# A change to a kernel

A Trainium2 kernel in Tile. Each change is traced through the code before it is run; then its result is given, and at the end why.

## The inputs

From the reference program:

~~~python
D_MODEL = 1024
BATCH = 1
SEQ = 256
DEPTH = 2
HEAD_DIM = 64
SWA_HEADS = 8
SWA_KV_HEADS = 2
SWA_WINDOW = 128
SWA_BLOCK = SWA_WINDOW
RWKV_HEADS = 8
RWKV_DIM = RWKV_HEADS * HEAD_DIM
RWKV_W_LORA = 64
RWKV_A_LORA = 64
RWKV_G_LORA = 128
RWKV_GN_EPS = 64e-5
NSA_HEADS = 16
NSA_KV_HEADS = 4
CMP_LEN = 32
CMP_STRIDE = 16
CMP_HIDDEN = 256
SEL_LEN = 64
N_SEL = 8
NSA_WINDOW = 256
NSA_QBLOCK = 64
N_BRANCH = 3
D_FF = 2816
CONV_WIDTH = 3
NORM_EPS = 1e-6
N_EVEN = (DEPTH + 1) // 2
N_ODD = DEPTH // 2
SWA_Q_COLS = SWA_HEADS * HEAD_DIM
SWA_KV_COLS = SWA_KV_HEADS * HEAD_DIM
SWA_COLS = SWA_Q_COLS + 2 * SWA_KV_COLS
RWKV_SPLITS = (RWKV_DIM, RWKV_DIM, RWKV_DIM, RWKV_W_LORA, RWKV_A_LORA, RWKV_G_LORA)
RWKV_COLS = sum(RWKV_SPLITS)
HY_COLS = SWA_COLS + RWKV_COLS
HY_OUT = SWA_Q_COLS + RWKV_DIM
NSA_KV_COLS = NSA_KV_HEADS * HEAD_DIM
NSA_SPLITS = (NSA_HEADS * HEAD_DIM,) + (NSA_KV_COLS,) * 6 + (NSA_HEADS * N_BRANCH,)
NSA_COLS = sum(NSA_SPLITS)
N_MIXERS = 2
def setup_inputs(seed=0):
    out = dict(first_inputs(seed))
    for name, value in second_inputs(seed + 1).items():
        if name != "x":
            out[name + "_2"] = value
    return out
def setup_inputs(seed=0):
    import zlib
    import numpy as np
    out = dict(_drawn_inputs(seed))
    spreads = {}
    factors = {'swa_sinks': 2.867,
     'rwkv_ln_b': 5.994,
     'nsa_cmp_pos_k': 8.0,
     'ffn_conv_b': 6.701,
     'b_mod_2': 2.996,
     'ssd_conv_b_2': 8.0,
     'ssd_d_2': 8.0,
     'ssd_norm_g_2': 4.263,
     'mla_q_norm_g_2': 8.0,
     'mla_kv_norm_g_2': 8.0,
     'mla_w_uq_2': 2.71,
     'mla_q_head_g_2': 8.0,
     'mla_k_head_g_2': 8.0}
    for name, (base, spread) in spreads.items():
        noise = np.random.default_rng([zlib.crc32(name.encode()), seed]).standard_normal(out[name].shape)
        drawn = base * np.exp(spread * noise) if base else spread * noise
        out[name] = jnp.asarray(drawn.astype(out[name].dtype))
    for name, factor in factors.items():
        out[name] = (out[name] * factor).astype(out[name].dtype)
    return out
~~~

## The kernel

This version passes the check below. Parts that the changes do not touch are left out, as marked.

~~~python
import math
from contextlib import ExitStack
import numpy as np
import concourse.bass as bass
import concourse.tile as tile
from concourse import mybir
F32 = mybir.dt.float32
F32R = mybir.dt.float32r
I32 = mybir.dt.int32
AF = mybir.ActivationFunctionType
ALU = mybir.AluOpType
AX = mybir.AxisListType
PSUM = bass.MemoryType.PSUM
D_MODEL = 1024
T = 256
NC8 = 8
D_FF = 2816
EPS = 1e-6
NEG = -1.0e30
NRAW, NHL, K4, RW = 3, 2, 13, 10
class CB:
    def __init__(self):
        self.parts, self.off, self.n = [], {}, 0
    def add(self, name, a):
        a = np.asarray(a, np.float32).reshape(128, -1)
        self.off[name] = (self.n, a.shape[1])
        self.parts.append(a)
        self.n += a.shape[1]
# ... lines 29 to 33 left out
    same = (p // 64) == (j // 64)
# ... lines 35 to 71 left out
class Net:
    def __init__(self, ctx, tc, ins):
        self.tc = tc
        self.nc = tc.nc
        self.ins = ins
        self.cp = ctx.enter_context(tc.tile_pool(name="const", bufs=1))
        self.wp = ctx.enter_context(tc.tile_pool(name="weights", bufs=1))
        self.ap = ctx.enter_context(tc.tile_pool(name="acts", bufs=1))
        self.pp = ctx.enter_context(tc.tile_pool(name="psum", bufs=1, space=PSUM))
        self.dp = ctx.enter_context(tc.tile_pool(name="scratch", bufs=1, space=bass.MemoryType.DRAM))
        self.n = 0
        self.cols = {}
        self.consts()
    def uid(self, s):
        self.n += 1
        return f"{s}_{self.n}"
    def mm_ps(self):
        return self.pp.tile([128, 512], F32, name=self.uid("mm"), tag="mm", bufs=4)
    def acc_ps(self):
        return self.pp.tile([128, 512], F32, name=self.uid("ac"), tag="acc", bufs=4)
    def t(self, shape, name, dt=F32):
        n = int(np.prod(shape[1:]))
        tag, bufs = next((f"t{m}", b) for m, b in ((16, 24), (64, 12), (128, 8), (256, 12), (257, 2)) if n <= m)
        if n > 128 and n <= 256:
            tag = "k1"
        return self.ap.tile(list(shape), dt, name=self.uid(name), tag=tag, bufs=bufs)
    def k1(self, shape=(128, 256), dt=F32):
        return self.ap.tile(list(shape), dt, name=self.uid("k1"), tag="k1", bufs=12)
    def k2(self, shape=(128, 512)):
        return self.ap.tile(list(shape), F32, name=self.uid("k2"), tag="k2", bufs=5)
    def k4(self, shape=(128, 1024), dt=F32):
        return self.ap.tile(list(shape), dt, name=self.uid("k4"), tag="k4", bufs=K4)
    def rw(self, shape=(128, 1024)):
        return self.ap.tile(list(shape), F32, name=self.uid("rw"), tag="rw", bufs=RW)
    def consts(self):
        nc = self.nc
        cb = make_consts()
        self.cb = cb
        ct = self.cp.tile([128, cb.n], F32, name="constt")
        nc.sync.dma_start(ct, self.ins["const"])
        self.const = lambda n: ct[:, cb.off[n][0]:cb.off[n][0] + cb.off[n][1]]
        self.ident = self.const("ident")
        self.ones = self.cp.tile([128, 128], F32, name="ones")
        nc.vector.memset(self.ones, 1.0)
        self.mhalf = self.cp.tile([128, 64], F32, name="mhalf")
        nc.gpsimd.memset(self.mhalf, -0.5)
        self.hsel = []
        for h in range(2):
            s = self.cp.tile([128, 128], F32, name=f"hsel{h}")
            nc.vector.memset(s, 0.0)
            hs = slice(h * 64, h * 64 + 64)
            nc.vector.tensor_copy(s[hs, h * 64:h * 64 + 64], self.const("istk")[hs])
            self.hsel.append(s)
        self.sinks = self.cp.tile([128, 8], F32, name="sinks")
        if "swa_sinks" in self.ins:
            nc.sync.dma_start(self.sinks, self.ins["swa_sinks"].to_broadcast([128, 8]))
    def load_cols(self, items):
# ... lines 129 to 143 left out
        for name, ap, n in items:
            self.cols[name] = self.cp.tile([128, n], F32, name="col_" + name)
# ... lines 146 to 153 left out
    def weights(self, parts, n, shape, eng=None):
        nc = self.nc
        raw = self.wp.tile([128, n], F32, name=self.uid("raw"), tag="raw", bufs=NRAW)
        rv = shape(raw)
        for view, ap in parts:
            nc.sync.dma_start(view(rv), ap)
        hi = self.wp.tile([128, n], F32R, name=self.uid("hi"), tag="hi", bufs=NHL)
        lo = self.wp.tile([128, n], F32R, name=self.uid("lo"), tag="lo", bufs=NHL)
# ... lines 162 to 166 left out
        return shape(hi), shape(lo)
    def wchunk(self, W, k0, nk, c0, nc_):
        ap = W[k0 * 128:(k0 + nk) * 128, c0:c0 + nc_].rearrange("(k p) c -> p k c", p=128)
        return self.weights([(lambda v: v, ap)], nk * nc_, lambda x: x.rearrange("p (k c) -> p k c", k=nk))
    def mm3(self, out, wh, wl, ah, al, start, stop, **kw):
        nc = self.nc
        nc.tensor.matmul(out, wh, ah, start=start, stop=False, **kw)
        nc.tensor.matmul(out, wh, al, start=False, stop=False, **kw)
        nc.tensor.matmul(out, wl, ah, start=False, stop=stop, **kw)
    def split(self, src, hi, lo, eng="pool"):
        nc = self.nc
        nc.scalar.copy(hi, src)
        (nc.gpsimd if eng == "pool" else nc.vector).tensor_sub(lo, src, hi.bitcast(F32))
    def hl(self, n):
        m = max(1, n // 4)
        per = n // m
        if per == 2:
            a = self.k4([128, 2, 2, 256], F32R)
            return [a[:, 0, j] for j in range(2)], [a[:, 1, j] for j in range(2)]
        out = []
        for _ in range(2):
            ts_ = [self.k4([128, per, 256], F32R) for _ in range(m)]
            out.append([ts_[j // per][:, j % per] for j in range(n)])
        return out
    def rstd_bc(self, srcs, D=1024, eps=EPS):
        nc = self.nc
        acc = self.k1()
        for i, s in enumerate(srcs):
            if i == 0:
                nc.scalar.activation(acc, s, AF.Square)
            else:
                sq = self.k1()
                nc.scalar.activation(sq, s, AF.Square)
                nc.vector.tensor_add(acc, acc, sq)
        ps = self.mm_ps()
        for tt in range(2):
            nc.tensor.matmul(ps[:, tt * 128:(tt + 1) * 128], acc[:, tt * 128:(tt + 1) * 128], self.ones,
                             start=True, stop=True)
        v = self.t([128, 2], "rs2")
        nc.vector.tensor_scalar(v, ps[:, 0:256:128], 1.0 / D, eps, op0=ALU.mult, op1=ALU.add)
        r = self.t([128, 2], "rs2b")
        nc.gpsimd.tensor_tensor(r, v, self.mhalf[:, :2], op=ALU.pow)
        bc = self.mm_ps()
        for tt in range(2):
            nc.tensor.matmul(bc[:, tt * 128:(tt + 1) * 128], r[:, tt:tt + 1].to_broadcast([128, 128]), self.ident,
                             start=True, stop=True)
        rb = self.k1()
        nc.scalar.copy(rb, bc[:, :256])
        return rb
    def prenorm(self, x, g, tag="h"):
        nc = self.nc
        rb = self.rstd_bc([x[:, c, :] for c in range(8)])
        hh, hl = self.hl(8)
        for c in range(8):
            h = self.k1()
            nc.vector.scalar_tensor_tensor(h, x[:, c, :], g[:, c:c + 1], rb, op0=ALU.mult, op1=ALU.mult)
            self.split(h, hh[c], hl[c], "pool" if c % 2 else "dve")
        return hh, hl
    def postnorm_add(self, x, srcs, g):
        nc = self.nc
        rb = self.rstd_bc(srcs)
        for c in range(8):
            m = self.k1()
            nc.vector.scalar_tensor_tensor(m, srcs[c], g[:, c:c + 1], rb, op0=ALU.mult, op1=ALU.mult)
            (nc.gpsimd if c % 2 else nc.vector).tensor_add(x[:, c, :], x[:, c, :], m)
    def ffn(self, hh, hl, Wa, Wb, Wd, elem):
        nc = self.nc
        acc = [self.acc_ps() for _ in range(4)]
        nfc = D_FF // 128
        ng = nfc // 2
        ups = {}
        def up(g):
            ga = self.wchunk(Wa, 0, 8, g * 256, 256)
            gb = self.wchunk(Wb, 0, 8, g * 256, 256)
            ah, al = self.hl(2)
            for j in range(2):
                ps = []
                for (wh, wl) in (ga, gb):
                    p = self.mm_ps()
                    for k in range(8):
                        c = slice(j * 128, (j + 1) * 128)
                        self.mm3(p[:, :256], wh[:, k, c], wl[:, k, c], hh[k], hl[k], k == 0, k == 7)
                    ps.append(p)
                o = self.k1()
                elem(2 * g + j, ps[0][:, :256], ps[1][:, :256], o)
                self.split(o, ah[j], al[j], "pool")
            ups[g] = (ah, al)
        def down(g, last=False):
            wh, wl = self.wchunk(Wd, g * 2, 2, 0, 1024)
            ah, al = ups.pop(g)
            order = [(j, m) for m in range(8) for j in range(2)] if last else [(j, m) for j in range(2) for m in range(8)]
            for j, m in order:
                c = slice(m * 128, (m + 1) * 128)
                first = g == 0 and j == 0
                self.mm3(acc[m // 2][:, (m % 2) * 256:(m % 2) * 256 + 256], wh[:, j, c], wl[:, j, c],
                         ah[j], al[j], first and m % 2 == 0, g == ng - 1 and j == 1,
                         skip_group_check=True)
        for g in range(ng):
            up(g)
            if g:
                down(g - 1)
        down(ng - 1, True)
        return [acc[m // 2][:, (m % 2) * 256:(m % 2) * 256 + 256] for m in range(8)]
    def conv_ffn(self, x, layer):
        nc, ins = self.nc, self.ins
        cw = [self.cols[f"convw{layer}{i}"] for i in range(3)]
        cb = self.cols[f"convb{layer}"]
        hh, hl = self.prenorm(x, self.cols["ffn_pre"][:, layer * 8:layer * 8 + 8])
        W = ins["ffn_w_up"][layer]
        def elem(j, pa, pb, o):
            c = self.k1()
            nc.scalar.activation(c, pa, AF.Identity, bias=cb[:, j:j + 1], scale=cw[2][:, j:j + 1])
            nc.vector.scalar_tensor_tensor(c[:, 2:], pa[:, :254], cw[0][:, j:j + 1], c[:, 2:], op0=ALU.mult, op1=ALU.add)
            nc.vector.scalar_tensor_tensor(c[:, 1:], pa[:, :255], cw[1][:, j:j + 1], c[:, 1:], op0=ALU.mult, op1=ALU.add)
            gl = self.k1()
            nc.scalar.activation(gl, c, AF.Gelu_apprx_tanh)
            nc.vector.tensor_mul(o, gl, pb)
        m = self.ffn(hh, hl, W[:, :D_FF], W[:, D_FF:], ins["ffn_w_down"][layer], elem)
        self.postnorm_add(x, m, self.cols["ffn_post"][:, layer * 8:layer * 8 + 8])
    def load_x(self, src):
        nc = self.nc
        x = self.ap.tile([128, 8, 256], F32, name="xres", tag="xres", bufs=1)
        for tt in range(2):
            st = self.k4()
            nc.sync.dma_start(st, src[tt * 128:(tt + 1) * 128, :])
            for q in range(2):
                ps = self.mm_ps()
                for c in range(4):
                    nc.tensor.transpose(ps[:, c * 128:(c + 1) * 128], st[:, (q * 4 + c) * 128:(q * 4 + c + 1) * 128], self.ident)
                nc.scalar.copy(x[:, q * 4:q * 4 + 4, tt * 128:(tt + 1) * 128], ps.rearrange("p (c t) -> p c t", c=4))
        return x
    def store_x(self, x, dst):
        nc = self.nc
        for tt in range(2):
            st = self.k4()
            for q in range(2):
                ps = self.mm_ps()
                for c in range(4):
                    nc.tensor.transpose(ps[:, c * 128:(c + 1) * 128], x[:, q * 4 + c, tt * 128:(tt + 1) * 128], self.ident)
                nc.scalar.copy(st[:, q * 512:(q + 1) * 512], ps)
            nc.sync.dma_start(dst[tt * 128:(tt + 1) * 128, :], st)
    def all_cols(self):
        ins = self.ins
        f = lambda nm, r: ins[nm].rearrange(r + " -> (" + r + ")")
        it = [("mix_pre", f("mix_pre_g", "l d"), 16), ("mu", f("rwkv_mu", "l d"), 14)]
        for nm in ("w0", "a0", "k_k", "k_a", "ln_g", "ln_b"):
            it.append((nm, f("rwkv_" + nm, "l d"), 4))
        it.append(("r_k", f("rwkv_r_k", "l h d"), 4))
        for nm in ("mix_post", "ffn_pre", "ffn_post"):
            it.append((nm, f(nm + "_g", "l d"), 16))
        for l in range(2):
            it += [(f"convw{l}{i}", ins["ffn_conv_w"][l, i], 22) for i in range(3)]
            it.append((f"convb{l}", ins["ffn_conv_b"][l], 22))
        it.append(("norm_g", f("norm_g_2", "l s d"), 48))
        it += [(f"bmod{l}", ins["b_mod_2"][l], 72) for l in range(2)]
        it += [(f"ssd_cw{i}", ins["ssd_conv_w_2"][0, i], 32) for i in range(5)]
        it += [("ssd_cb", ins["ssd_conv_b_2"][0], 32), ("ssd_ng", ins["ssd_norm_g_2"][0], 16),
               ("mla_qg", ins["mla_q_norm_g_2"][0], 3), ("mla_kg", ins["mla_kv_norm_g_2"][0], 2)]
        self.load_cols(it)
        self.cond(ins["c_2"][0])
        self.ssd_cols()
    def hybrid(self, x, layer=0):
        nc, ins, col = self.nc, self.ins, self.cols
        C = self.const
        W = ins["hy_w_in"][0]
        hh, hl = self.prenorm(x, col["mix_pre"][:, layer * 8:layer * 8 + 8])
        def fm(wh, wl, c):
            p = self.mm_ps()
            for k in range(8):
                self.mm3(p[:, :256], wh[:, k, c], wl[:, k, c], hh[k], hl[k], k == 0, k == 7)
            return p[:, :256]
        zt = {}
        def mixed(j, p):
            z = self.t([128, 257], "zpad")
            nc.gpsimd.memset(z[:, 0:1], 0.0)
            nc.scalar.copy(z[:, 1:257], p)
            d = self.k1()
            nc.gpsimd.tensor_sub(d, z[:, 0:256], z[:, 1:257])
            return z, d
# ... lines 346 to 355 left out
        nc.scalar.activation(sg, sg, AF.Tanh, scale=0.5)
# ... lines 357 to 376 left out
        ps = [self.acc_ps() for _ in range(4)]
        for hf in range(2):
# ... lines 379 to 389 left out
        wh, wl = self.wchunk(W, 0, 8, 512, 256)
# ... lines 391 to 412 left out
        self.postnorm_add(x, m, col["mix_post"][:, layer * 8:layer * 8 + 8])
    def swa_rows(self, W, k0, v):
        if k0 >= 4:
            return [(v, W[k0 * 128:(k0 + 2) * 128, :].rearrange("(k p) c -> p k c", p=128))]
        out = []
        for half in range(2):
            r0 = half * 256 + k0 * 64
            out.append((v[half * 64:(half + 1) * 64], W[r0:r0 + 128, :].rearrange("(k d) c -> d k c", d=64)))
        return out
    def out_proj(self, oh, ol, W, rows, nk=8):
        acc = [self.acc_ps() for _ in range(4)]
        for k0 in range(0, nk, 2):
            n = 2048
            raw = self.wp.tile([128, n], F32, name=self.uid("raw"), tag="raw", bufs=NRAW)
# ... lines 427 to 437 left out
    def split_w(self, raw, n, shape):
        nc = self.nc
        hi = self.wp.tile([128, n], F32R, name=self.uid("hi"), tag="hi", bufs=NHL)
        lo = self.wp.tile([128, n], F32R, name=self.uid("lo"), tag="lo", bufs=NHL)
        for a in range(0, n, 1024):
            b = min(n, a + 1024)
            nc.scalar.copy(hi[:, a:b], raw[:, a:b])
            nc.vector.tensor_sub(lo[:, a:b], raw[:, a:b], hi[:, a:b].bitcast(F32))
        return shape(hi), shape(lo)
    def wpairs(self, W, k0, nk, c0):
        nc = self.nc
        n = nk * 512
        raw = self.wp.tile([128, n], F32, name=self.uid("raw"), tag="raw", bufs=NRAW)
        nc.sync.dma_start(raw.rearrange("p (k c) -> p k c", k=nk),
                          W[k0 * 128:(k0 + nk) * 128, c0:c0 + 512].rearrange("(k p) c -> p k c", p=128))
        hi = self.wp.tile([128, n], F32R, name=self.uid("hi"), tag="hi", bufs=NHL)
        lo = self.wp.tile([128, n], F32R, name=self.uid("lo"), tag="lo", bufs=NHL)
# ... lines 455 to 514 left out
        nc, C, col = self.nc, self.const, self.cols
        blk = C("blk")
# ... lines 517 to 564 left out
        nc.scalar.activation(wi, cum, AF.Exp, scale=-1.0)
# ... lines 566 to 575 left out
    def rwkv_heads(self, g, rt, kt, kap, bt, vT, cum, bon, g2, sg, out):
        nc, C, col, ident = self.nc, self.const, self.cols, self.ident
        blk, istk = C("blk"), C("istk")
        cs = (2 * g, 2 * g + 1)
# ... lines 580 to 602 left out
        dsc = self.dp.tile([64, 256], F32, name=self.uid("dsc"), tag="dsc", bufs=2)
# ... lines 604 to 621 left out
        msc = self.dp.tile([64, 256], F32, name=self.uid("msc"), tag="msc", bufs=2)
# ... lines 623 to 673 left out
        Z = self.rw([128, 2, 4, 128])
# ... lines 675 to 688 left out
        FH = self.rw([128, 2, 4, 128])
# ... lines 690 to 702 left out
        S = self.rw([128, 4, 4, 64])
        Sb = self.rw([128, 4, 2, 128])
        nc.gpsimd.memset(Sb, 0.0)
        sv = S.rearrange("p q (c h) i -> p q c h i", h=2)
# ... lines 707 to 764 left out
    def lane_ap(t, b):
        return t[b * 8:b * 8 + 8].rearrange("m (i j) -> i m j", i=16)
    def tok_major(self, parts, hh, hl, n):
        ps = [self.acc_ps() for _ in range(2)]
        for tt in range(2):
            ts_ = slice(tt * 128, (tt + 1) * 128)
            for k0, wh, wl in parts:
                for k in range(wh.shape[1]):
                    a = k0 + k
                    o = ps[tt][:, :n]
                    self.nc.tensor.matmul(o, hh[a][:, ts_], wh[:, k], start=a == 0, stop=False)
                    self.nc.tensor.matmul(o, hh[a][:, ts_], wl[:, k], start=False, stop=False)
                    self.nc.tensor.matmul(o, hl[a][:, ts_], wh[:, k], start=False, stop=a == 7)
        return ps
    def nsa(self, x, layer=1):
        nc, ins, col = self.nc, self.ins, self.cols
        C = self.const
        W = ins["nsa_w_in"][0]
        hh, hl = self.prenorm(x, col["mix_pre"][:, layer * 8:layer * 8 + 8])
        def fm(wh, wl, j):
            p = self.mm_ps()
            c = slice(j * 128, (j + 1) * 128)
            for k in range(8):
                self.mm3(p[:, :256], wh[:, k, c], wl[:, k, c], hh[k], hl[k], k == 0, k == 7)
            return p[:, :256]
# ... lines 790 to 855 left out
        self.postnorm_add(x, m, col["mix_post"][:, layer * 8:layer * 8 + 8])
    def nsa_rows(self, W, k0, v):
        pp, r0 = k0 // 4, k0 % 4
        out = []
        for half in range(2):
            a = (8 * pp + 4 * half + r0) * 64
            out.append((v[half * 64:(half + 1) * 64], W[a:a + 128, :].rearrange("(k d) c -> d k c", d=64)))
        return out
    def compress(self, cmp_):
        nc, ins = self.nc, self.ins
        kcz = self.k1([128, 2, 2, 64])
        nc.gpsimd.memset(kcz, 0.0)
        VC = [self.k1([128, 128]) for _ in range(2)]
        for v in VC:
            nc.gpsimd.memset(v, 0.0)
        for i, nm in enumerate("kv"):
# ... lines 872 to 878 left out
            X = self.k4([128, 16, 4, 16])
# ... lines 880 to 889 left out
            for b in range(2):
                raw = self.wp.tile([128, 2048], F32, name=self.uid("raw"), tag="raw", bufs=NRAW)
# ... lines 892 to 925 left out
        bias = C("cmpb").rearrange("p (q h c) -> p q h c", q=2, c=15)[:, qb]
# ... lines 927 to 1012 left out
    def cond(self, c_ap):
        nc = self.nc
        self.load_cols([("cvec", c_ap, 8)])
        c = self.cols["cvec"]
        th = self.t([128, 8], "cth")
        nc.scalar.activation(th, c, AF.Tanh, scale=0.5)
        nc.vector.tensor_scalar(th, th, 0.5, 0.5, op0=ALU.mult, op1=ALU.add)
        self.cnd = self.cp.tile([128, 8], F32, name="cond")
        nc.vector.tensor_mul(self.cnd, c, th)
        self.mod = [self.cp.tile([128, 72], F32, name=f"mod{i}") for i in range(2)]
    def mod_block(self, layer, blk):
        nc, ins = self.nc, self.ins
        W = ins["w_mod_2"][layer]
        acc = self.k4()
        for k0 in range(0, 8, 2):
            raw = self.wp.tile([128, 2048], F32, name=self.uid("raw"), tag="raw", bufs=NRAW)
            rv = raw.rearrange("p (k c) -> p k c", k=2)
            nc.sync.dma_start(rv, W[k0 * 128:(k0 + 2) * 128, blk * 1024:(blk + 1) * 1024].rearrange("(k p) c -> p k c", p=128))
            for k in range(2):
                cs = self.cnd[:, k0 + k:k0 + k + 1]
                if k0 + k == 0:
                    nc.scalar.mul(acc, rv[:, k, :], cs)
                else:
                    nc.vector.scalar_tensor_tensor(acc, rv[:, k, :], cs, acc, op0=ALU.mult, op1=ALU.add)
        for hf in range(2):
            p = self.mm_ps()
            for i in range(4):
                j = hf * 4 + i
                nc.tensor.matmul(p[:, i * 128:(i + 1) * 128], acc[:, j * 128:(j + 1) * 128], self.ones, start=True, stop=True)
            a = blk * 8 + hf * 4
            nc.vector.tensor_add(self.mod[layer][:, a:a + 4], p[:, 0:512:128], self.cols[f"bmod{layer}"][:, a:a + 4])
    def modulate(self, x, layer, sub):
        nc = self.nc
        mod = self.mod[layer]
        sh = mod[:, sub * 24:sub * 24 + 8]
        sc = mod[:, sub * 24 + 8:sub * 24 + 16]
        gs = self.t([128, 8], "gs")
        gi = (layer * 3 + sub) * 8
        nc.vector.scalar_tensor_tensor(gs, sc, 1.0, self.cols["norm_g"][:, gi:gi + 8], op0=ALU.add, op1=ALU.mult)
        rb = self.rstd_bc([x[:, c, :] for c in range(8)])
        hh, hl = self.hl(8)
        for c in range(8):
            h = self.k1()
            nc.vector.scalar_tensor_tensor(h, x[:, c, :], gs[:, c:c + 1], rb, op0=ALU.mult, op1=ALU.mult)
            nc.vector.tensor_scalar(h, h, sh[:, c:c + 1], None, op0=ALU.add)
            self.split(h, hh[c], hl[c], "pool" if c % 2 else "dve")
        return hh, hl
    def gated_add(self, x, srcs, layer, sub, w):
        nc = self.nc
        g = self.t([128, 8], "gcol")
        a = sub * 24 + 16
        nc.vector.tensor_scalar(g, self.mod[layer][:, a:a + 8], w, None, op0=ALU.mult)
        for c in range(8):
            nc.vector.scalar_tensor_tensor(x[:, c, :], srcs[c], g[:, c:c + 1], x[:, c, :], op0=ALU.mult, op1=ALU.add)
    def swiglu(self, x, layer, i):
        nc, ins = self.nc, self.ins
        sub = 2 * i
        hh, hl = self.modulate(x, layer, sub)
        def elem(j, pa, pb, o):
            s = self.k1()
            nc.scalar.activation(s, pa, AF.Silu)
            nc.vector.tensor_mul(o, s, pb)
        m = self.ffn(hh, hl, ins["ffn_w_gate_2"][layer, i], ins["ffn_w_up_2"][layer, i], ins["ffn_w_down_2"][layer, i], elem)
        self.gated_add(x, m, layer, sub, 0.5)
    def ssd(self, x, layer=0):
        nc, ins, col = self.nc, self.ins, self.cols
        C = self.const
        W = ins["ssd_w_in_2"][0]
        Wo = ins["ssd_w_out_2"][0]
        hh, hl = self.modulate(x, layer, 1)
        def fm(wh, wl, c):
            p = self.mm_ps()
            for k in range(8):
                self.mm3(p[:, :256], wh[:, k, c], wl[:, k, c], hh[k], hl[k], k == 0, k == 7)
            return p[:, :256]
        wh, wl = self.wchunk(W, 0, 8, 6208 - 128, 128)
# ... lines 1089 to 1093 left out
        bias, alog = self.dtcols[:, 0:1], self.dtcols[:, 1:2]
# ... lines 1095 to 1118 left out
        scr = self.dp.tile([64, 256], F32, name="cumscr", tag="cumscr", bufs=1)
        nc.sync.dma_start(scr, cu[hs])
        acc = [self.acc_ps() for _ in range(4)]
        cw, cb = self.cw_half, self.cb_half
        def conv(p, j, out):
            c = self.k1()
            w = lambda i: cw[:, i, j:j + 1]
            nc.scalar.activation(c, p, AF.Identity, bias=cb[:, j:j + 1], scale=w(2))
            stt = nc.vector.scalar_tensor_tensor
            stt(c[:, 1:], p[:, :255], w(1), c[:, 1:], op0=ALU.mult, op1=ALU.add)
            stt(c[:, 2:], p[:, :254], w(0), c[:, 2:], op0=ALU.mult, op1=ALU.add)
            stt(c[:, :255], p[:, 1:], w(3), c[:, :255], op0=ALU.mult, op1=ALU.add)
            stt(c[:, :254], p[:, 2:], w(4), c[:, :254], op0=ALU.mult, op1=ALU.add)
            th = self.k1()
            nc.scalar.activation(th, c, AF.Tanh)
            stt(out, th, 1.0, c, op0=ALU.add, op1=ALU.mult)
        st = {}
        def proj(g):
            parts = []
            raw = self.wp.tile([128, 2048], F32, name=self.uid("raw"), tag="raw", bufs=NRAW)
# ... lines 1139 to 1157 left out
        def quad(g):
# ... lines 1159 to 1172 left out
            for ub in range(2):
# ... lines 1174 to 1181 left out
                E = self.rw([128, 4, 2, 128])
# ... lines 1183 to 1192 left out
                M = self.rw([128, 4, 2, 128])
# ... lines 1194 to 1202 left out
            for i in range(2):
# ... lines 1204 to 1209 left out
                j = 2 * g + i
                nc.vector.scalar_tensor_tensor(y[:, i, :], bc[:, 2 + i, :], self.dcol[:, j:j + 1], p, op0=ALU.mult, op1=ALU.add)
                nc.vector.scalar_tensor_tensor(y[:, i, :], y[:, i, :], 0.5, sz[:, i, :], op0=ALU.mult, op1=ALU.mult)
            rb = self.rstd_bc([y[:, i, :] for i in range(2)], D=256)
            ah, al = self.hl(2)
            for i in range(2):
                j = 2 * g + i
                nc.vector.scalar_tensor_tensor(y[:, i, :], y[:, i, :], col["ssd_ng"][:, j:j + 1], rb, op0=ALU.mult, op1=ALU.mult)
                self.split(y[:, i, :], ah[i], al[i])
            st["o", g] = (ah, al)
        def outp(g, last):
            wh, wl = self.wchunk(Wo, g * 2, 2, 0, 1024)
            ah, al = st.pop(("o", g))
            order = [(j, m) for m in range(8) for j in range(2)] if last else [(j, m) for j in range(2) for m in range(8)]
            for j, m in order:
                c = slice(m * 128, (m + 1) * 128)
                self.mm3(acc[m // 2][:, (m % 2) * 256:(m % 2) * 256 + 256], wh[:, j, c], wl[:, j, c], ah[j], al[j],
                         g == 0 and j == 0 and m % 2 == 0, last and j == 1, skip_group_check=True)
# ... lines 1228 to 1238 left out
    def ssd_cols(self):
        nc, ins, col = self.nc, self.ins, self.cols
        self.ones256 = self.cp.tile([128, 256], F32, name="ones256")
        nc.gpsimd.memset(self.ones256, 1.0)
        self.cw_half = self.cp.tile([128, 5, 32], F32, name="cwh")
        self.cb_half = self.cp.tile([128, 32], F32, name="cbh")
        for i in range(5):
            nc.vector.tensor_scalar(self.cw_half[:, i, :], col[f"ssd_cw{i}"], 0.5, None, op0=ALU.mult)
        nc.vector.tensor_scalar(self.cb_half, col["ssd_cb"], 0.5, None, op0=ALU.mult)
        self.dtcols = self.cp.tile([128, 2], F32, name="dtcols")
        nc.sync.dma_start(self.dtcols[64:128, 0:1], ins["ssd_dt_bias_2"][0].rearrange("a (h o) -> (a h) o", o=1))
        nc.sync.dma_start(self.dtcols[64:128, 1:2], ins["ssd_a_log_2"][0].rearrange("a (h o) -> (a h) o", o=1))
        self.dcol = self.cp.tile([128, 16], F32, name="dcol")
        d = ins["ssd_d_2"]
        for h in range(2):
            nc.sync.dma_start(self.dcol[h * 64:h * 64 + 64, :], bass.AP(tensor=d.tensor, offset=d.offset + h, ap=[[0, 64], [2, 16]]))
    def rope_tables(self, positions):
# ... lines 1256 to 1260 left out
        sc = self.cp.tile([128, 2, 2, 16], F32, name="sincos")
# ... lines 1262 to 1283 left out
    def mla(self, x, layer=1):
        nc, ins, col = self.nc, self.ins, self.cols
        W = ins["mla_w_in_2"][0]
        hh, hl = self.modulate(x, layer, 1)
        pq = [self.acc_ps() for _ in range(2)]
        pk = [self.acc_ps() for _ in range(2)]
        for k0, nk in ((0, 3), (3, 3), (6, 2)):
# ... lines 1291 to 1314 left out
        sv = ss.rearrange("p (t i) -> p t i", i=2)
# ... lines 1316 to 1337 left out
        self.rope_tables(ins["positions_2"])
        def up(Wu, i0, n, c0, cn, tt, wh, wl):
            p = self.mm_ps()
            ts_ = slice(tt * 128, (tt + 1) * 128)
            for k in range(n):
                o = p[:, :cn]
                nc.tensor.matmul(o, lh[i0 + k][:, ts_], wh[:, k, c0:c0 + cn], start=k == 0, stop=False)
                nc.tensor.matmul(o, lh[i0 + k][:, ts_], wl[:, k, c0:c0 + cn], start=False, stop=False)
                nc.tensor.matmul(o, ll[i0 + k][:, ts_], wh[:, k, c0:c0 + cn], start=False, stop=k == n - 1)
            return p[:, :cn]
# ... lines 1348 to 1436 left out
        self.gated_add(x, m, layer, 1, 1.0)
    def rope(self, o1, o2, x1, x2, cs, sn, shape):
        nc = self.nc
        n = shape[1] * shape[2]
        t = [self.t([128, 64], "ropet")[:, :n].rearrange("p (a b) -> p a b", a=shape[1]) for _ in range(4)]
        nc.vector.tensor_tensor(t[0], x1, cs, op=ALU.mult)
        nc.vector.tensor_tensor(t[1], x2, sn, op=ALU.mult)
        nc.vector.tensor_tensor(o1, t[0], t[1], op=ALU.subtract)
        nc.vector.tensor_tensor(t[2], x2, cs, op=ALU.mult)
        nc.vector.tensor_tensor(t[3], x1, sn, op=ALU.mult)
        nc.vector.tensor_tensor(o2, t[2], t[3], op=ALU.add)
_INS = ['x', 'mix_pre_g', 'mix_post_g', 'ffn_pre_g', 'ffn_post_g', 'hy_w_in', 'hy_w_out', 'swa_sinks', 'rwkv_mu',
# ... lines 1449 to 1455 left out
def body(tc, ins, out):
    with ExitStack() as ctx:
# ... lines 1458 to 1460 left out
        n.hybrid(x, 0)
        n.conv_ffn(x, 0)
        n.nsa(x, 1)
        n.conv_ffn(x, 1)
        for i in range(2):
            for b in range(9):
                n.mod_block(i, b)
            n.swiglu(x, i, 0)
            if i == 0:
                n.ssd(x, 0)
            else:
                n.mla(x, 1)
            n.swiglu(x, i, 1)
        n.store_x(x, out[0])
def kernel(**inputs):
    import concourse.bacc as bacc
    from concourse.bass_utils import run_bass_kernel_spmd
    nc = bacc.Bacc("TRN2", target_bir_lowering=False, num_devices=1)
    arrays, ins = {}, {}
    consts = np.concatenate(make_consts().parts, 1)
    for name in _INS + ["const"]:
        a = np.ascontiguousarray(consts if name == "const" else inputs[name])
        arrays[f"in_{name}_dram"] = a
        ins[name] = nc.dram_tensor(f"in_{name}_dram", a.shape, mybir.dt.from_np(a.dtype), kind="ExternalInput").ap()
    out = nc.dram_tensor("out_0_dram", (1, T, D_MODEL), F32, kind="ExternalOutput").ap()
    with tile.TileContext(nc) as tc:
        body(tc, ins, out)
    r = run_bass_kernel_spmd(nc, [arrays], core_ids=[0])
    return r.results[0]["out_0_dram"]
~~~

## The check

Each version is built for the chip and then run in the instruction-level simulator with its race detector on. The run must end, and the outputs must be finite and agree with the reference within bounds. A version can fail by a data race, a semaphore race, a deadlock, NaN or inf, wrong values, a read of memory that it has not written, or a refusal by the build. The simulator fills memory that was never written with NaN and refuses most reads of bytes that still belong to an earlier tile. Tile gives a tile its slot at its first write; tiles of one tag take their slots in the order in which the code first writes them, while other ready work may be reordered; a deadlock over slots is found when the kernel is built.

## Change 1, to the kernel above

~~~diff
--- before.py
+++ after.py
@@ -80,6 +80,7 @@
         self.pp = ctx.enter_context(tc.tile_pool(name="psum", bufs=1, space=PSUM))
         self.dp = ctx.enter_context(tc.tile_pool(name="scratch", bufs=1, space=bass.MemoryType.DRAM))
         self.n = 0
+        self.bg, self.bg_rate = [], 0
         self.cols = {}
         self.consts()
     def uid(self, s):
@@ -101,6 +102,8 @@
         return self.ap.tile(list(shape), F32, name=self.uid("k2"), tag="k2", bufs=5)
     def k4(self, shape=(128, 1024), dt=F32):
         return self.ap.tile(list(shape), dt, name=self.uid("k4"), tag="k4", bufs=K4)
+    def u4(self, n):
+        return self.ap.tile([128, 4, n], F32R, name=self.uid("u4"), tag="k4", bufs=K4)
     def rw(self, shape=(128, 1024)):
         return self.ap.tile(list(shape), F32, name=self.uid("rw"), tag="rw", bufs=RW)
     def consts(self):
@@ -188,7 +191,7 @@
             ts_ = [self.k4([128, per, 256], F32R) for _ in range(m)]
             out.append([ts_[j // per][:, j % per] for j in range(n)])
         return out
-    def rstd_bc(self, srcs, D=1024, eps=EPS):
+    def rstd(self, srcs, D=1024, eps=EPS, ps=None):
         nc = self.nc
         acc = self.k1()
         for i, s in enumerate(srcs):
@@ -198,7 +201,7 @@
                 sq = self.k1()
                 nc.scalar.activation(sq, s, AF.Square)
                 nc.vector.tensor_add(acc, acc, sq)
-        ps = self.mm_ps()
+        ps = (ps or self.acc_ps)()
         for tt in range(2):
             nc.tensor.matmul(ps[:, tt * 128:(tt + 1) * 128], acc[:, tt * 128:(tt + 1) * 128], self.ones,
                              start=True, stop=True)
@@ -206,74 +209,125 @@
         nc.vector.tensor_scalar(v, ps[:, 0:256:128], 1.0 / D, eps, op0=ALU.mult, op1=ALU.add)
         r = self.t([128, 2], "rs2b")
         nc.gpsimd.tensor_tensor(r, v, self.mhalf[:, :2], op=ALU.pow)
-        bc = self.mm_ps()
+        return r
+    def rstd_bc(self, srcs, D=1024, eps=EPS, ps=None):
+        nc = self.nc
+        r = self.rstd(srcs, D, eps, ps)
+        bc = (ps or self.acc_ps)()
         for tt in range(2):
             nc.tensor.matmul(bc[:, tt * 128:(tt + 1) * 128], r[:, tt:tt + 1].to_broadcast([128, 128]), self.ident,
                              start=True, stop=True)
         rb = self.k1()
         nc.scalar.copy(rb, bc[:, :256])
-        return rb
-    def prenorm(self, x, g, tag="h"):
-        nc = self.nc
-        rb = self.rstd_bc([x[:, c, :] for c in range(8)])
+        return rb, r
+    def pre_u(self, x, g, shift=None):
+        nc = self.nc
+        n = 258 if shift is not None else 256
+        tiles = [[self.u4(n) for _ in range(2)] for _ in range(2)]
+        uh = [tiles[0][c // 4][:, c % 4] for c in range(8)]
+        ul = [tiles[1][c // 4][:, c % 4] for c in range(8)]
+        for c in range(8):
+            h, l = uh[c][:, :256], ul[c][:, :256]
+            nc.scalar.mul(h, x[:, c, :], g[:, c:c + 1])
+            nc.vector.scalar_tensor_tensor(l, x[:, c, :], g[:, c:c + 1], h.bitcast(F32), op0=ALU.mult, op1=ALU.subtract)
+        if shift is not None:
+            for b in range(2):
+                sv = shift[:, b * 4:b * 4 + 4].rearrange("p (c o) -> p c o", o=1).to_broadcast([128, 4, 2])
+                h, l = tiles[0][b][:, :, 256:258], tiles[1][b][:, :, 256:258]
+                nc.gpsimd.tensor_copy(h, sv)
+                nc.gpsimd.tensor_tensor(l, sv, h.bitcast(F32), op=ALU.subtract)
+        return uh, ul
+    def pre_h(self, x, g, rb, shift=None):
+        nc = self.nc
         hh, hl = self.hl(8)
         for c in range(8):
             h = self.k1()
             nc.vector.scalar_tensor_tensor(h, x[:, c, :], g[:, c:c + 1], rb, op0=ALU.mult, op1=ALU.mult)
+            if shift is not None:
+                nc.vector.tensor_scalar(h, h, shift[:, c:c + 1], None, op0=ALU.add)
             self.split(h, hh[c], hl[c], "pool" if c % 2 else "dve")
         return hh, hl
+    def prenorm(self, x, g):
+        rb, _ = self.rstd_bc([x[:, c, :] for c in range(8)])
+        return self.pre_h(x, g, rb)
     def postnorm_add(self, x, srcs, g):
         nc = self.nc
-        rb = self.rstd_bc(srcs)
+        rb, _ = self.rstd_bc(srcs, ps=self.mm_ps)
         for c in range(8):
             m = self.k1()
             nc.vector.scalar_tensor_tensor(m, srcs[c], g[:, c:c + 1], rb, op0=ALU.mult, op1=ALU.mult)
             (nc.gpsimd if c % 2 else nc.vector).tensor_add(x[:, c, :], x[:, c, :], m)
-    def ffn(self, hh, hl, Wa, Wb, Wd, elem):
-        nc = self.nc
-        acc = [self.acc_ps() for _ in range(4)]
-        nfc = D_FF // 128
-        ng = nfc // 2
+    def ffn(self, x, g, shift, Wa, Wb, Wd, elem):
+        nc = self.nc
+        ng = D_FF // 256
         ups = {}
-        def up(g):
-            ga = self.wchunk(Wa, 0, 8, g * 256, 256)
-            gb = self.wchunk(Wb, 0, 8, g * 256, 256)
+        uh, ul = self.pre_u(x, g, shift)
+        nu = 258 if shift is not None else 256
+        h = []
+        def tile_mms(p, w, j, ah, al, n):
+            for k in range(8):
+                c = slice(j * 128, (j + 1) * 128)
+                self.mm3(p[:, :n], w[0][:, k, c], w[1][:, k, c], ah[k], al[k], k == 0, k == 7)
+        def up(g_):
+            ws = [self.wchunk(W, 0, 8, g_ * 256, 256) for W in (Wa, Wb)]
             ah, al = self.hl(2)
+            if g_ == 0:
+                ps = [[self.mm_ps() for _ in range(2)] for _ in range(2)]
+                for k in range(8):
+                    for j in range(2):
+                        for i in range(2):
+                            c = slice(j * 128, (j + 1) * 128)
+                            self.mm3(ps[j][i][:, :nu], ws[i][0][:, k, c], ws[i][1][:, k, c], uh[k], ul[k], k == 0, k == 7)
+                rb, _ = self.rstd_bc([x[:, c, :] for c in range(8)])
             for j in range(2):
-                ps = []
-                for (wh, wl) in (ga, gb):
-                    p = self.mm_ps()
-                    for k in range(8):
-                        c = slice(j * 128, (j + 1) * 128)
-                        self.mm3(p[:, :256], wh[:, k, c], wl[:, k, c], hh[k], hl[k], k == 0, k == 7)
-                    ps.append(p)
                 o = self.k1()
-                elem(2 * g + j, ps[0][:, :256], ps[1][:, :256], o)
+                if g_ == 0:
+                    s = None
+                    if shift is not None:
+                        s = self.t([128, 2], "ffs")
+                        for i in range(2):
+                            nc.vector.tensor_copy(s[:, i:i + 1], ps[j][i][:, 256:257])
+                    elem(j, ps[j][0][:, :256], ps[j][1][:, :256], o, (rb, s))
+                else:
+                    pj = [self.mm_ps() for _ in range(2)]
+                    for i in range(2):
+                        tile_mms(pj[i], ws[i], j, h[0], h[1], 256)
+                    elem(2 * g_ + j, pj[0][:, :256], pj[1][:, :256], o, None)
                 self.split(o, ah[j], al[j], "pool")
-            ups[g] = (ah, al)
-        def down(g, last=False):
-            wh, wl = self.wchunk(Wd, g * 2, 2, 0, 1024)
-            ah, al = ups.pop(g)
+            if g_ == 0:
+                h.extend(self.pre_h(x, g, rb, shift))
+            ups[g_] = (ah, al)
+        def down(g_, last=False):
+            wh, wl = self.wchunk(Wd, g_ * 2, 2, 0, 1024)
+            ah, al = ups.pop(g_)
             order = [(j, m) for m in range(8) for j in range(2)] if last else [(j, m) for j in range(2) for m in range(8)]
             for j, m in order:
                 c = slice(m * 128, (m + 1) * 128)
-                first = g == 0 and j == 0
+                first = g_ == 0 and j == 0
                 self.mm3(acc[m // 2][:, (m % 2) * 256:(m % 2) * 256 + 256], wh[:, j, c], wl[:, j, c],
-                         ah[j], al[j], first and m % 2 == 0, g == ng - 1 and j == 1,
+                         ah[j], al[j], first and m % 2 == 0, g_ == ng - 1 and j == 1,
                          skip_group_check=True)
-        for g in range(ng):
-            up(g)
-            if g:
-                down(g - 1)
+        up(0)
+        up(1)
+        acc = [self.acc_ps() for _ in range(4)]
+        down(0)
+        self.background()
+        for g_ in range(2, ng):
+            up(g_)
+            down(g_ - 1)
+            self.background()
         down(ng - 1, True)
         return [acc[m // 2][:, (m % 2) * 256:(m % 2) * 256 + 256] for m in range(8)]
     def conv_ffn(self, x, layer):
         nc, ins = self.nc, self.ins
         cw = [self.cols[f"convw{layer}{i}"] for i in range(3)]
         cb = self.cols[f"convb{layer}"]
-        hh, hl = self.prenorm(x, self.cols["ffn_pre"][:, layer * 8:layer * 8 + 8])
         W = ins["ffn_w_up"][layer]
-        def elem(j, pa, pb, o):
+        def elem(j, pa, pb, o, scale):
+            if scale is not None:
+                t = self.k1()
+                nc.vector.tensor_mul(t, scale[0], pa)
+                pa = t
             c = self.k1()
             nc.scalar.activation(c, pa, AF.Identity, bias=cb[:, j:j + 1], scale=cw[2][:, j:j + 1])
             nc.vector.scalar_tensor_tensor(c[:, 2:], pa[:, :254], cw[0][:, j:j + 1], c[:, 2:], op0=ALU.mult, op1=ALU.add)
@@ -281,8 +335,18 @@
             gl = self.k1()
             nc.scalar.activation(gl, c, AF.Gelu_apprx_tanh)
             nc.vector.tensor_mul(o, gl, pb)
-        m = self.ffn(hh, hl, W[:, :D_FF], W[:, D_FF:], ins["ffn_w_down"][layer], elem)
+            if scale is not None:
+                nc.vector.tensor_mul(o, o, scale[0])
+        m = self.ffn(x, self.cols["ffn_pre"][:, layer * 8:layer * 8 + 8], None, W[:, :D_FF], W[:, D_FF:],
+                     ins["ffn_w_down"][layer], elem)
         self.postnorm_add(x, m, self.cols["ffn_post"][:, layer * 8:layer * 8 + 8])
+    def background(self):
+        for _ in range(self.bg_rate):
+            if self.bg:
+                self.bg.pop(0)()
+    def finish_background(self, n=0):
+        while len(self.bg) > n:
+            self.bg.pop(0)()
     def load_x(self, src):
         nc = self.nc
         x = self.ap.tile([128, 8, 256], F32, name="xres", tag="xres", bufs=1)
@@ -1020,43 +1084,43 @@
         self.cnd = self.cp.tile([128, 8], F32, name="cond")
         nc.vector.tensor_mul(self.cnd, c, th)
         self.mod = [self.cp.tile([128, 72], F32, name=f"mod{i}") for i in range(2)]
-    def mod_block(self, layer, blk):
-        nc, ins = self.nc, self.ins
-        W = ins["w_mod_2"][layer]
-        acc = self.k4()
-        for k0 in range(0, 8, 2):
-            raw = self.wp.tile([128, 2048], F32, name=self.uid("raw"), tag="raw", bufs=NRAW)
-            rv = raw.rearrange("p (k c) -> p k c", k=2)
-            nc.sync.dma_start(rv, W[k0 * 128:(k0 + 2) * 128, blk * 1024:(blk + 1) * 1024].rearrange("(k p) c -> p k c", p=128))
-            for k in range(2):
-                cs = self.cnd[:, k0 + k:k0 + k + 1]
-                if k0 + k == 0:
-                    nc.scalar.mul(acc, rv[:, k, :], cs)
-                else:
-                    nc.vector.scalar_tensor_tensor(acc, rv[:, k, :], cs, acc, op0=ALU.mult, op1=ALU.add)
-        for hf in range(2):
-            p = self.mm_ps()
-            for i in range(4):
-                j = hf * 4 + i
-                nc.tensor.matmul(p[:, i * 128:(i + 1) * 128], acc[:, j * 128:(j + 1) * 128], self.ones, start=True, stop=True)
-            a = blk * 8 + hf * 4
-            nc.vector.tensor_add(self.mod[layer][:, a:a + 4], p[:, 0:512:128], self.cols[f"bmod{layer}"][:, a:a + 4])
-    def modulate(self, x, layer, sub):
-        nc = self.nc
+    def queue_mod(self, layer):
+        nc = self.nc
+        W = self.ins["w_mod_2"][layer]
+        st = {}
+        def part(blk, k):
+            raw = self.rw()
+            nc.sync.dma_start(raw, W[k * 128:(k + 1) * 128, blk * 1024:(blk + 1) * 1024])
+            cs = self.cnd[:, k:k + 1]
+            if k == 0:
+                st[0] = self.rw()
+                nc.scalar.mul(st[0], raw, cs)
+            else:
+                nc.vector.scalar_tensor_tensor(st[0], raw, cs, st[0], op0=ALU.mult, op1=ALU.add)
+        def total(blk):
+            acc = st[0]
+            for hf in range(2):
+                p = self.mm_ps()
+                for i in range(4):
+                    j = hf * 4 + i
+                    nc.tensor.matmul(p[:, i * 128:(i + 1) * 128], acc[:, j * 128:(j + 1) * 128], self.ones, start=True, stop=True)
+                a = blk * 8 + hf * 4
+                nc.vector.tensor_add(self.mod[layer][:, a:a + 4], p[:, 0:512:128], self.cols[f"bmod{layer}"][:, a:a + 4])
+        for blk in range(9):
+            for k in range(8):
+                self.bg.append(lambda blk=blk, k=k: part(blk, k))
+            self.bg.append(lambda blk=blk: total(blk))
+    def mod_cols(self, layer, sub):
         mod = self.mod[layer]
-        sh = mod[:, sub * 24:sub * 24 + 8]
-        sc = mod[:, sub * 24 + 8:sub * 24 + 16]
         gs = self.t([128, 8], "gs")
         gi = (layer * 3 + sub) * 8
-        nc.vector.scalar_tensor_tensor(gs, sc, 1.0, self.cols["norm_g"][:, gi:gi + 8], op0=ALU.add, op1=ALU.mult)
-        rb = self.rstd_bc([x[:, c, :] for c in range(8)])
-        hh, hl = self.hl(8)
-        for c in range(8):
-            h = self.k1()
-            nc.vector.scalar_tensor_tensor(h, x[:, c, :], gs[:, c:c + 1], rb, op0=ALU.mult, op1=ALU.mult)
-            nc.vector.tensor_scalar(h, h, sh[:, c:c + 1], None, op0=ALU.add)
-            self.split(h, hh[c], hl[c], "pool" if c % 2 else "dve")
-        return hh, hl
+        self.nc.vector.scalar_tensor_tensor(gs, mod[:, sub * 24 + 8:sub * 24 + 16], 1.0, self.cols["norm_g"][:, gi:gi + 8],
+                                            op0=ALU.add, op1=ALU.mult)
+        return gs, mod[:, sub * 24:sub * 24 + 8]
+    def modulate(self, x, layer, sub):
+        gs, sh = self.mod_cols(layer, sub)
+        rb, _ = self.rstd_bc([x[:, c, :] for c in range(8)])
+        return self.pre_h(x, gs, rb, sh)
     def gated_add(self, x, srcs, layer, sub, w):
         nc = self.nc
         g = self.t([128, 8], "gcol")
@@ -1067,12 +1131,21 @@
     def swiglu(self, x, layer, i):
         nc, ins = self.nc, self.ins
         sub = 2 * i
-        hh, hl = self.modulate(x, layer, sub)
-        def elem(j, pa, pb, o):
+        gs, sh = self.mod_cols(layer, sub)
+        def elem(j, pa, pb, o, scale):
             s = self.k1()
-            nc.scalar.activation(s, pa, AF.Silu)
-            nc.vector.tensor_mul(o, s, pb)
-        m = self.ffn(hh, hl, ins["ffn_w_gate_2"][layer, i], ins["ffn_w_up_2"][layer, i], ins["ffn_w_down_2"][layer, i], elem)
+            if scale is None:
+                nc.scalar.activation(s, pa, AF.Silu)
+                nc.vector.tensor_mul(o, s, pb)
+            else:
+                rb, sc = scale
+                t = self.k1()
+                nc.vector.tensor_mul(t, rb, pa)
+                nc.scalar.activation(s, t, AF.Silu, bias=sc[:, 0:1])
+                t = self.k1()
+                nc.vector.tensor_mul(t, rb, pb)
+                nc.vector.scalar_tensor_tensor(o, t, sc[:, 1:2], s, op0=ALU.add, op1=ALU.mult)
+        m = self.ffn(x, gs, sh, ins["ffn_w_gate_2"][layer, i], ins["ffn_w_up_2"][layer, i], ins["ffn_w_down_2"][layer, i], elem)
         self.gated_add(x, m, layer, sub, 0.5)
     def ssd(self, x, layer=0):
         nc, ins, col = self.nc, self.ins, self.cols
@@ -1122,7 +1195,7 @@
         cw, cb = self.cw_half, self.cb_half
         def conv(p, j, out):
             c = self.k1()
-            w = lambda i: cw[:, i, j:j + 1]
+            w = lambda i: cw[i][:, j:j + 1]
             nc.scalar.activation(c, p, AF.Identity, bias=cb[:, j:j + 1], scale=w(2))
             stt = nc.vector.scalar_tensor_tensor
             stt(c[:, 1:], p[:, :255], w(1), c[:, 1:], op0=ALU.mult, op1=ALU.add)
@@ -1210,7 +1283,7 @@
                 j = 2 * g + i
                 nc.vector.scalar_tensor_tensor(y[:, i, :], bc[:, 2 + i, :], self.dcol[:, j:j + 1], p, op0=ALU.mult, op1=ALU.add)
                 nc.vector.scalar_tensor_tensor(y[:, i, :], y[:, i, :], 0.5, sz[:, i, :], op0=ALU.mult, op1=ALU.mult)
-            rb = self.rstd_bc([y[:, i, :] for i in range(2)], D=256)
+            rb, _ = self.rstd_bc([y[:, i, :] for i in range(2)], D=256, ps=self.mm_ps)
             ah, al = self.hl(2)
             for i in range(2):
                 j = 2 * g + i
@@ -1240,11 +1313,10 @@
         nc, ins, col = self.nc, self.ins, self.cols
         self.ones256 = self.cp.tile([128, 256], F32, name="ones256")
         nc.gpsimd.memset(self.ones256, 1.0)
-        self.cw_half = self.cp.tile([128, 5, 32], F32, name="cwh")
-        self.cb_half = self.cp.tile([128, 32], F32, name="cbh")
-        for i in range(5):
-            nc.vector.tensor_scalar(self.cw_half[:, i, :], col[f"ssd_cw{i}"], 0.5, None, op0=ALU.mult)
-        nc.vector.tensor_scalar(self.cb_half, col["ssd_cb"], 0.5, None, op0=ALU.mult)
+        self.cw_half = [col[f"ssd_cw{i}"] for i in range(5)]
+        self.cb_half = col["ssd_cb"]
+        for t in self.cw_half + [self.cb_half]:
+            nc.vector.tensor_scalar(t, t, 0.5, None, op0=ALU.mult)
         self.dtcols = self.cp.tile([128, 2], F32, name="dtcols")
         nc.sync.dma_start(self.dtcols[64:128, 0:1], ins["ssd_dt_bias_2"][0].rearrange("a (h o) -> (a h) o", o=1))
         nc.sync.dma_start(self.dtcols[64:128, 1:2], ins["ssd_a_log_2"][0].rearrange("a (h o) -> (a h) o", o=1))
@@ -1458,19 +1530,21 @@
         n = Net(ctx, tc, ins)
         x = n.load_x(ins["x"][0])
         n.all_cols()
+        n.queue_mod(0)
         n.hybrid(x, 0)
+        n.bg_rate = 4
         n.conv_ffn(x, 0)
         n.nsa(x, 1)
         n.conv_ffn(x, 1)
-        for i in range(2):
-            for b in range(9):
-                n.mod_block(i, b)
-            n.swiglu(x, i, 0)
-            if i == 0:
-                n.ssd(x, 0)
-            else:
-                n.mla(x, 1)
-            n.swiglu(x, i, 1)
+        n.finish_background()
+        n.queue_mod(1)
+        n.swiglu(x, 0, 0)
+        n.ssd(x, 0)
+        n.swiglu(x, 0, 1)
+        n.finish_background()
+        n.swiglu(x, 1, 0)
+        n.mla(x, 1)
+        n.swiglu(x, 1, 1)
         n.store_x(x, out[0])
 def kernel(**inputs):
     import concourse.bacc as bacc
~~~

### Trace

**Step 1. Hunks in order.**
- `Net.__init__`: adds `self.bg, self.bg_rate`, plain Python state.
- `u4`: [128, 4, n] F32R on tag `k4`.
- `rstd`/`rstd_bc`: split, take `ps`, default bank tag moves from `mm` to `acc`, and `rstd_bc` now returns a pair.
- `pre_u`, `pre_h`, `prenorm`, `postnorm_add`: new operand builders; postnorm passes `ps=self.mm_ps`.
- `ffn`: the first group runs on unnormalised x·g in four `mm` banks with 256 or 258 columns; `acc` is created later; calls `background()`.
- `conv_ffn`, `swiglu`: `elem` gains `scale`.
- `queue_mod`, `mod_cols`: modulation becomes 81 queued closures on tag `rw`, replacing `k4` and `raw`.
- `ssd`, `ssd_cols`: halved conv weights stay in the column tiles; `w(i)` indexes a list.
- `body`: new order.

**Step 2. SBUF space.** Does `u4(258)` enlarge every `k4` slot? It is 4·258·4 = 4128 bytes against 4096, a multiple of 32, so 13 slots grow by 416 bytes. The removed tiles `cwh` (5·32·4 = 640) and `cbh` (128) return 768. The net is −352 bytes per partition. No other pool gains a slot; `ffs` and `gs` use the existing t16 tag. Space closes.

**Step 3. PSUM slots.** Both tags have 4 banks. In `up(0)` four `mm` tiles are live: `ps[0][0]`, `ps[0][1]`, `ps[1][0]`, `ps[1][1]`, first written in that order at k = 0. Could the rstd inside wait on them? `rb, _ = self.rstd_bc(...)` uses `acc_ps`, two tiles, both released after `tensor_scalar` and `scalar.copy`. The new ffn accumulators are created only after `up(1)`, so none is held there, and accumulators of earlier phases are drained by `postnorm_add` or `gated_add`, whose x results this phase reads. `up(1)` needs `mm` slots, freed once `elem` has read group 0. At the end four `acc` banks are live in `postnorm_add`, which uses `mm`. `quad` holds four `acc` and passes `self.mm_ps`. `modulate` in ssd precedes its `acc`, and in mla precedes `pq`, `pk`. No cycle is found.

**Step 4. Accumulation in banks.** Four interleaved groups in `up(0)` lie in four different banks, each with start at k = 0 and stop at k = 7, 258 ≤ 512 columns. The Trainium skill's PSUM page says a first matmul clears the written bits of its whole bank and quadrants, so groups in separate banks do not disturb each other. In `down`, `first and m % 2 == 0` starts each bank once, with m = 1 overwriting cleared columns; order j = 0 over all m keeps that for g_ = 0, since `last` is false there.

**Step 5. `k4` slots.** Live in ffn: 4 from `pre_u`, 1 from `hl(2)` (`per == 2` path), 4 from `hl(8)`, 1 for group 1: 10 of 13. First-write order is u, then ah of group 0, then h, then ah of group 1. `tiles[0][0]`, `tiles[1][0]` come at c = 0, and the other pair at c = 4. Closed.

**Step 6. `k1` slots.** `rb` lives through both `elem` calls and `pre_h`; beside it are o, t, c, gl or o, s, two t, and rotating h. `o` is created early but first written late, which slot-at-first-write tolerates. Twelve slots cover this. `gs` stays live until `pre_h`, with only v, r and two `ffs` drawn from its 24-slot tag.

**Step 7. Weights.** `ws` holds two hi and two lo, equal to NHL = 2, as ga and gb did. `up(1)` needs new pairs after all group 0 matmuls, which depend only on `uh`, `ul` and those weights, never on `up(1)`. Closed.

**Step 8. Algebra.** Convolution layer: `t = rb*pa`, with rb varying over token columns and equal on all partitions, taken before the time shift. The gate is gelu(...)·pb, then `tensor_mul(o, o, scale[0])` supplies rb for pb. Correct. Swiglu: h = x·gs·rb + sh, so Wᵀh = rb·(Wᵀ(x·gs)) + Wᵀsh. Column 256 gives Wᵀsh; `bias=sc[:, 0:1]` takes i = 0 (gate) and `(t + sc[:, 1:2]) * s` takes i = 1. Group 1 onward uses `h[0], h[1]` from `h.extend(self.pre_h(...))`, executed at the end of `up(0)`. Indices 2·g_+j match.

**Step 9. Unwritten bytes.** The matmul reads 258 columns. Columns 0:256 are written by `scalar.mul` and the subtract; 256:258 by the two GpSimd operations on both halves b = 0, 1. For `shift=None` the tile is 256 wide and `nu` is 256. All covered.

**Step 10. Operand legality.** The two GpSimd operations in `pre_u` touch only `mod` and `u4`, both SBUF. The source is [128, 4, 1] broadcast to [128, 4, 2], and the output has step 258 elements. F32R outputs from GpSimd already occur in `split`. `l` is formed by subtracting the stored `h.bitcast(F32)`, so the pair sums to the value. Each Vector instruction reading PSUM has one such tensor: `rb, pa`; `rb, pb`; `gl, pb`. `scalar.mul` with a column scalar was used by the removed block.

**Step 11. Background count.** Each ffn calls `background()` once, then for g_ = 2..10: 10 calls × 4 = 40. Two convolution layers run 80 of 81, and `finish_background()` runs the last `total(8)` before `mod_cols(0, …)`. Layer 1: 40 in each of two swiglu, then one before `swiglu(x, 1, 0)`. Is `st[0]` overwritten early? The list is k = 0..7 then total, per block, popped in order. The defaults `blk=blk, k=k` bind correctly; `W` and `st` are per call. `total` reads `bmod` and writes columns a..a+3; 9·8 = 72.

**Step 12. `rw` slots across phases.** After 40 items, block 4 has done k = 0..3, so one `rw` accumulator stays live through nsa, and later through ssd. Does either need all ten? Printed ssd allocations are `E` and `M`, one pair per ub; nsa prints none. Lines of nsa, quad and proj are left out, so this stays a residual risk. Queuing starts before hybrid but the rate is 0 there, so the rwkv block keeps ten.

**Step 13. Halved columns.** `tensor_scalar(t, t, 0.5, …)` works in place on separate tiles `ssd_cw0..4` and `ssd_cb`, after `load_cols`. `conv` reads `cw[i][:, j:j+1]` and `cb[:, j:j+1]`. Printed code has no other reader of the unhalved columns; left-out parts of proj and quad are not guessed at. Tile orders the in-place write before the reads.

**Step 14. Weighing.** No printed line yields a certain fault. The riskiest new access is the matmul read of shift columns 256:258, closed by `nc.gpsimd.tensor_copy(h, sv)` and the following subtract. The next is the `rw` accumulator held through nsa and ssd, where a slot deadlock would need ten other live tiles. The forecast is that the version passes.

Verdict before the run: it passes the check (chance of passing: 77 in 100).

### Result

The version passed the check.

## Why change 1 passed

A near version deadlocked:

~~~text
DeadlockException: Deadlock detected!
Tile hi_564_2894 (needed by I-2896, InstTensorCopy from kernel.py::168) is waiting for a slot of tag 'hi' of pool 'weights' (bufs=2); all of that tag's slots are held by hi_520_2680, hi_523_2688.
Tile ac_502_2622 (needed by I-2623, InstMatmult from kernel.py::206) is waiting for a slot of tag 'acc' of pool 'psum' (bufs=4); all of that tag's slots are held by ac_478_2369, ac_479_2370, ac_480_2371, ac_481_2372.
Tile raw_592_3102 (needed by I-3103, InstDMACopy from kernel.py::162) is waiting for a slot of tag 'raw' of pool 'weights' (bufs=3); all of that tag's slots are held by raw_563_2892, raw_566_2900, raw_584_3033.
[cut]
~~~

From that version to this one:

~~~diff
--- before.py
+++ after.py
@@ -192,5 +192,5 @@
             out.append([ts_[j // per][:, j % per] for j in range(n)])
         return out
-    def rstd(self, srcs, D=1024, eps=EPS):
+    def rstd(self, srcs, D=1024, eps=EPS, ps=None):
         nc = self.nc
         acc = self.k1()
@@ -202,5 +202,5 @@
                 nc.scalar.activation(sq, s, AF.Square)
                 nc.vector.tensor_add(acc, acc, sq)
-        ps = self.acc_ps()
+        ps = (ps or self.acc_ps)()
         for tt in range(2):
             nc.tensor.matmul(ps[:, tt * 128:(tt + 1) * 128], acc[:, tt * 128:(tt + 1) * 128], self.ones,
@@ -211,8 +211,8 @@
         nc.gpsimd.tensor_tensor(r, v, self.mhalf[:, :2], op=ALU.pow)
         return r
-    def rstd_bc(self, srcs, D=1024, eps=EPS):
-        nc = self.nc
-        r = self.rstd(srcs, D, eps)
-        bc = self.acc_ps()
+    def rstd_bc(self, srcs, D=1024, eps=EPS, ps=None):
+        nc = self.nc
+        r = self.rstd(srcs, D, eps, ps)
+        bc = (ps or self.acc_ps)()
         for tt in range(2):
             nc.tensor.matmul(bc[:, tt * 128:(tt + 1) * 128], r[:, tt:tt + 1].to_broadcast([128, 128]), self.ident,
@@ -253,5 +253,5 @@
     def postnorm_add(self, x, srcs, g):
         nc = self.nc
-        rb, _ = self.rstd_bc(srcs)
+        rb, _ = self.rstd_bc(srcs, ps=self.mm_ps)
         for c in range(8):
             m = self.k1()
@@ -1284,5 +1284,5 @@
                 nc.vector.scalar_tensor_tensor(y[:, i, :], bc[:, 2 + i, :], self.dcol[:, j:j + 1], p, op0=ALU.mult, op1=ALU.add)
                 nc.vector.scalar_tensor_tensor(y[:, i, :], y[:, i, :], 0.5, sz[:, i, :], op0=ALU.mult, op1=ALU.mult)
-            rb, _ = self.rstd_bc([y[:, i, :] for i in range(2)], D=256)
+            rb, _ = self.rstd_bc([y[:, i, :] for i in range(2)], D=256, ps=self.mm_ps)
             ah, al = self.hl(2)
             for i in range(2):
~~~

The near version broke on the bank tag of the RMS statistics in `postnorm_add`. Its `srcs` after `ffn`, and by the name numbers after `out_proj`, are slices of four `acc` tiles. They are read again by `scalar_tensor_tensor(m, srcs[c], ..., rb, ...)`, so they cannot be released until `rb` exists. The tag has `bufs=4`.

The near version's `rstd` took `ps = self.acc_ps()`. That fifth tile needs a slot freed only by reads that need its own result. The message names it: `ac_502_2622`, for an `InstMatmult`, waits on `acc` held by `ac_478` to `ac_481`. The numbering fits `out_proj` followed by `postnorm_add`: four accumulators, twelve names for four raw/hi/lo sets, eight `k1` tiles, then 502. Which phase called it is not printed; likely `hybrid`. The `hi` and `raw` waits are likely the later `ffn`, stalled behind it.

`rb, _ = self.rstd_bc(srcs, ps=self.mm_ps)` moves both statistics tiles to `mm`. `quad` gets the same argument, because `ssd` keeps four `acc` tiles from its first `outp` past its last; a deadlock there alone is not run. In `ffn` the default stays safe because `acc` is allocated after `up(1)`.

The deciding rule, a tile waits while all slots of its tag are held, comes from the message and the code. The build found this, so nothing reached a chip.

The trace in hindsight. The forecast was right. Step 3 decided it: `postnorm_add` "uses `mm`", `quad` "passes `self.mm_ps`", and the ffn accumulators come "only after `up(1)`". The first is the line on which the near version's reported deadlock turns; the second is the same repair at a call site that the message does not name, and the third is the same in both versions. Recounted: k4 growth 13 × 32 = 416 bytes against 768 returned; k4 live 4 + 1 + 4 + 1 = 10 of 13; background 10 × 4 = 40 per ffn, 80 of 81 items after two.

Step 12, on the `rw` accumulator held through `nsa` and `ssd`, and step 13, on other readers of the halved columns, rested on left-out lines. The pass settles both for the build and the simulator; a chip is not run.

To carry over. When a shared helper's scratch tile moves to another slot tag, list at every call site which tiles of that tag are still to be read after the helper returns, and compare that count plus the helper's own tiles with `bufs`.
